# A change to a kernel

A Trainium2 kernel in Tile. Each change is traced through the code before it is run; then its result is given, and at the end why.

## The reference

~~~python
import jax, jax.numpy as jnp
from jax import lax
import numpy as np
D_MODEL = 1024
BATCH = 1
SEQ = 2048
DEPTH = 1
N_ATTN_HEADS = 8
HEAD_DIM = 64
ATTN_WIDTH = N_ATTN_HEADS * HEAD_DIM
DILATED_PATTERNS = ((128, 1), (512, 4), (2048, 16))
SPAN = 128
MAX_DILATION = 16
PAD_MULT = MAX_DILATION * SPAN
LRU_WIDTH = D_MODEL // 2
N_LRU_BLOCKS = 8
LRU_BLOCK = LRU_WIDTH // N_LRU_BLOCKS
CONV_WIDTH = 4
LRU_C = 8.0
MIX_WIDTH = ATTN_WIDTH + LRU_WIDTH
IN_WIDTH = 3 * ATTN_WIDTH + 2 * LRU_WIDTH
D_FF = 4 * D_MODEL
NORM_EPS = 1e-6
kernel_name = "hybrid_dilated_attn_rglru_block"
def rms_norm(x, g):
    xf = x.astype(jnp.float32)
    y = xf * lax.rsqrt(jnp.mean(xf * xf, axis=-1, keepdims=True) + NORM_EPS)
    return (y * g.astype(jnp.float32)).astype(x.dtype)
def dilated_branch(q, k, v, window, dilation):
    b, sp, h, dh = q.shape
    span = window // dilation
    nb = sp // (dilation * span)
    def split(t):
        return t.reshape(b, nb, span, dilation, h, dh).transpose(0, 3, 4, 1, 2, 5)
    def with_prev(t):
        prev = jnp.pad(t, ((0, 0), (0, 0), (0, 0), (1, 0), (0, 0), (0, 0)))[:, :, :, :-1]
        return jnp.concatenate([prev, t], axis=4)
    qb = split(q)
    kb = with_prev(split(k))
    vb = with_prev(split(v))
    s = jnp.einsum('bchnqd,bchnkd->bchnqk', qb, kb,
                   preferred_element_type=jnp.float32) * (HEAD_DIM ** -0.5)
    qi = jnp.arange(span)[:, None]
    kj = jnp.arange(2 * span)[None, :]
    dist = span + qi - kj
    blk = jnp.arange(nb)[:, None, None]
    valid = (dist >= 0) & (dist <= span) & ((blk > 0) | (kj >= span))
    s = jnp.where(valid, s, -jnp.inf)
    mx = jnp.max(s, axis=-1, keepdims=True)
    p = jnp.exp(s - mx)
    den = jnp.sum(p, axis=-1)
    o = jnp.einsum('bchnqk,bchnkd->bchnqd', p, vb.astype(jnp.float32)) / den[..., None]
    lse = mx[..., 0] + jnp.log(den)
    o = o.transpose(0, 3, 4, 1, 2, 5).reshape(b, sp, h, dh)
    lse = lse.transpose(0, 3, 4, 1, 2).reshape(b, sp, h)
    return o, lse
def dilated_attention(q, k, v):
    b, s, h, dh = q.shape
    sp = -(-s // PAD_MULT) * PAD_MULT
    pad = ((0, 0), (0, sp - s), (0, 0), (0, 0))
    qp, kp, vp = jnp.pad(q, pad), jnp.pad(k, pad), jnp.pad(v, pad)
    outs, lses = [], []
    for window, dilation in DILATED_PATTERNS:
        o, l = dilated_branch(qp, kp, vp, window, dilation)
        outs.append(o)
        lses.append(l)
    wts = jax.nn.softmax(jnp.stack(lses, axis=0), axis=0)
    o = jnp.einsum('pbsh,pbshd->bshd', wts, jnp.stack(outs, axis=0))
    return o[:, :s].astype(q.dtype)
def causal_depthwise_conv(x, w, bias):
    c = x.shape[-1]
    y = lax.conv_general_dilated(x, w[:, None, :].astype(x.dtype), window_strides=(1,),
                                 padding=[(CONV_WIDTH - 1, 0)],
                                 dimension_numbers=('NWC', 'WIO', 'NWC'),
                                 feature_group_count=c)
    return y + bias.astype(x.dtype)
def rg_lru(x, w_r, b_r, w_i, b_i, lam):
    b, s, c = x.shape
    xf = x.astype(jnp.float32)
    xb = xf.reshape(b, s, N_LRU_BLOCKS, LRU_BLOCK)
    r = jax.nn.sigmoid(jnp.einsum('bsnc,ncd->bsnd', xb, w_r.astype(jnp.float32)).reshape(b, s, c)
                       + b_r.astype(jnp.float32))
    i = jax.nn.sigmoid(jnp.einsum('bsnc,ncd->bsnd', xb, w_i.astype(jnp.float32)).reshape(b, s, c)
                       + b_i.astype(jnp.float32))
    log_a = -LRU_C * r * jax.nn.softplus(-lam.astype(jnp.float32))
    a = jnp.exp(log_a)
    u = jnp.sqrt(-jnp.expm1(2.0 * log_a)) * (i * xf)
    def combine(left, right):
        a_l, h_l = left
        a_r, h_r = right
        return a_l * a_r, a_r * h_l + h_r
    _, h = lax.associative_scan(combine, (a, u), axis=1)
    return h.astype(x.dtype)
def hybrid_mixer(h, w_in, conv_w, conv_b, w_r, b_r, w_i, b_i, lam, w_out):
    b, s, _ = h.shape
    z = h @ w_in
    q, k, v, xr, gr = jnp.split(
        z, [ATTN_WIDTH, 2 * ATTN_WIDTH, 3 * ATTN_WIDTH, 3 * ATTN_WIDTH + LRU_WIDTH], axis=-1)
    shp = (b, s, N_ATTN_HEADS, HEAD_DIM)
    attn = dilated_attention(q.reshape(shp), k.reshape(shp), v.reshape(shp)).reshape(b, s, ATTN_WIDTH)
    xr = causal_depthwise_conv(xr, conv_w, conv_b)
    rec = rg_lru(xr, w_r, b_r, w_i, b_i, lam) * jax.nn.gelu(gr)
    return jnp.concatenate([attn.astype(h.dtype), rec.astype(h.dtype)], axis=-1) @ w_out
def squared_relu_mlp(h, w1, w2):
    a = jax.nn.relu(h @ w1)
    return (a * a) @ w2
def setup_inputs(seed: int = 0) -> dict:
    key = jax.random.key(seed)
    ks = jax.random.split(key, 20)
    f32 = jnp.float32
    def gain(k):
        return 1.0 + 0.05 * jax.random.normal(k, (DEPTH, D_MODEL), f32)
    u = jax.random.uniform(ks[10], (DEPTH, LRU_WIDTH), f32, 0.9, 0.999)
    a0 = u ** (1.0 / LRU_C)
    lru_lambda = jnp.log(a0) - jnp.log1p(-a0)
    return {
        "x": jax.random.normal(ks[0], (BATCH, SEQ, D_MODEL), f32),
        "mix_norm_pre": gain(ks[1]),
        "mix_norm_post": gain(ks[2]),
        "mlp_norm_pre": gain(ks[3]),
        "mlp_norm_post": gain(ks[4]),
        "w_in": jax.random.normal(ks[5], (DEPTH, D_MODEL, IN_WIDTH), f32) * D_MODEL ** -0.5,
        "conv_w": jax.random.normal(ks[6], (DEPTH, CONV_WIDTH, LRU_WIDTH), f32) * CONV_WIDTH ** -0.5,
        "conv_b": 0.01 * jax.random.normal(ks[7], (DEPTH, LRU_WIDTH), f32),
        "w_rgate": jax.random.normal(ks[8], (DEPTH, N_LRU_BLOCKS, LRU_BLOCK, LRU_BLOCK), f32) * LRU_BLOCK ** -0.5,
        "b_rgate": 0.01 * jax.random.normal(ks[9], (DEPTH, LRU_WIDTH), f32),
        "w_igate": jax.random.normal(ks[11], (DEPTH, N_LRU_BLOCKS, LRU_BLOCK, LRU_BLOCK), f32) * LRU_BLOCK ** -0.5,
        "b_igate": 0.01 * jax.random.normal(ks[12], (DEPTH, LRU_WIDTH), f32),
        "lru_lambda": lru_lambda,
        "w_out": jax.random.normal(ks[13], (DEPTH, MIX_WIDTH, D_MODEL), f32) * MIX_WIDTH ** -0.5,
        "w_ff_in": jax.random.normal(ks[14], (DEPTH, D_MODEL, D_FF), f32) * D_MODEL ** -0.5,
        "w_ff_out": jax.random.normal(ks[15], (DEPTH, D_FF, D_MODEL), f32) * D_FF ** -0.5,
    }
def reference(x, mix_norm_pre, mix_norm_post, mlp_norm_pre, mlp_norm_post, w_in, conv_w, conv_b,
              w_rgate, b_rgate, w_igate, b_igate, lru_lambda, w_out, w_ff_in, w_ff_out):
    for l in range(DEPTH):
        h = rms_norm(x, mix_norm_pre[l])
        m = hybrid_mixer(h, w_in[l], conv_w[l], conv_b[l], w_rgate[l], b_rgate[l],
                         w_igate[l], b_igate[l], lru_lambda[l], w_out[l])
        x = x + rms_norm(m, mix_norm_post[l])
        h = rms_norm(x, mlp_norm_pre[l])
        x = x + rms_norm(squared_relu_mlp(h, w_ff_in[l], w_ff_out[l]), mlp_norm_post[l])
    return x
_drawn_inputs = setup_inputs
def setup_inputs(seed=0):
    import zlib
    import numpy as np
    out = dict(_drawn_inputs(seed))
    spreads = {}
    factors = {'b_rgate': 30.511, 'b_igate': 23.993}
    for name, (base, spread) in spreads.items():
        noise = np.random.default_rng([zlib.crc32(name.encode()), seed]).standard_normal(out[name].shape)
        drawn = base * np.exp(spread * noise) if base else spread * noise
        out[name] = __import__('jax').numpy.asarray(drawn.astype(out[name].dtype))
    for name, factor in factors.items():
        out[name] = (out[name] * factor).astype(out[name].dtype)
    return out
~~~

## The kernel

This version passes the check below. Parts that the changes do not touch are left out, as marked.

~~~python
import collections
import contextlib
import numpy as np
import concourse.bass as bass
import concourse.tile as tile
from concourse import mybir
F32 = mybir.dt.float32
F32R = mybir.dt.float32r
AF = mybir.ActivationFunctionType
ALU = mybir.AluOpType
PSUM = bass.MemoryType.PSUM
DRAM = bass.MemoryType.DRAM
P = 128
S = 2048
D = 1024
KT = D // P
TB = 512
NTB = S // TB
HD = 64
NP = 4
NQ = S // P
DFF = 4096
HT = 1024
FT = DFF // P
FC = 2
NC = 4
MR = P // NC
NBH = HT // TB
NQH = HT // P
SQ2PI = 0.7978845608028654
EPS = 1e-6
NEG = -1.0e30
def f32(ap):
    return ap.bitcast(F32)
def by_residue(ap):
    return ap.rearrange("p (c m) -> p c m", c=NC)
def in_time(ap):
    return ap.rearrange("p (m c) -> p c m", c=NC)
def split(nc, hi, lo, src, lo_eng=None):
    return (nc.scalar.copy(out=hi, in_=src),
            (lo_eng or nc.vector).tensor_tensor(out=lo, in0=src, in1=f32(hi), op=ALU.subtract))
def rsqrt_mean(nc, pool, ss, k, name, eps, e=None):
# ... lines 43 to 58 left out
    else:
        v.tensor_scalar(out=t, in0=t, scalar1=1.5, scalar2=None, op0=ALU.add)
        v.tensor_tensor(out=r, in0=t, in1=r0, op=ALU.mult)
    return r
def sumsq(nc, p, acc, src, name):
    junk = p.tile([P, src.shape[-1]], mybir.dt.bfloat16, tag="junk", bufs=1, name=f"junk_{name}")
    nc.scalar.activation(out=junk, in_=src, func=AF.Square, accum_out=acc)
# ... lines 66 to 80 stand in the diff
        for half in range(2):
            k0 = half * (KT // 2)
            raw = (px or self.pa).tile([P, KT // 2, P], F32, tag="wraw", bufs=6 if px else 2, name=f"wraw{hf}_{ct}_{half}")
            nc.sync.dma_start(out=raw, in_=self.w_in[ct, :, k0:k0 + KT // 2, :])
            split(nc, hi[:, k0:k0 + KT // 2, :], lo[:, k0:k0 + KT // 2, :], raw, lo_eng=lo_eng or self.lo)
        return hi, lo
# ... lines 87 to 89 left out
        lo = p.tile([P, KT, P], F32R, tag="wL", bufs=4, name=f"wL0_{ct}")
        raws = [p.tile([P, KT // 2, P], F32, tag="wraw", bufs=6, name=f"wraw0_{ct}_{i}") for i in range(2)]
        jobs = list(START)
# ... lines 93 to 100 left out
    def load_norm(self, tb, px=None):
# ... lines 102 to 111 left out
                    t = self.pa.tile([P, TB], F32, tag="t512", bufs=3, name=f"xn{tb}_{j}_{i}")
# ... lines 113 to 116 left out
        self.norm[tb] = rsqrt_mean(nc, p, ss[:, 0, :], n, f"x{tb}", self.cst["eps"], nc.gpsimd if px else None)
    def load_x(self, tb, px=None, also=None):
        nc, p = self.nc, self.p
        cs = slice(tb * TB, (tb + 1) * TB)
# ... lines 121 to 143 left out
    def spread_norm(self, tb):
        nc, p, r = self.nc, self.p, self.norm[tb]
        pbc = self.bank("X", f"pbc{tb}")
        for j in range(TB // P):
            dg = self.pa.tile([P, P], F32, tag="dg", bufs=2, name=f"dg{tb}_{j}")
            nc.vector.tensor_scalar(out=dg, in0=self.cst["ident"], scalar1=r[:, j:j + 1], scalar2=None, op0=ALU.mult)
            nc.tensor.matmul(pbc[:, j * P:(j + 1) * P], self.cst["ones"], dg, start=True, stop=True)
        bcast = p.tile([P, TB], F32, tag="bc", bufs=2, name=f"bc{tb}")
        nc.scalar.copy(out=bcast, in_=pbc)
        self.bc[tb % NBH] = bcast
    def product(self, hf, ct, w, b, tag="P"):
        hi, lo = w
        pe = self.nc.tensor
        z = self.bank(tag, f"z{hf}_{ct}_{b}")
        for k in range(KT):
            hh, hl = self.h[b][k]
# ... lines 160 to 206 stand in the diff
        self.cw = p.tile([P, 4, 4], F32, tag="cw", name="cw")
        nc.gpsimd.dma_start(out=self.cw, in_=conv_w)
        vec = self.vec = {}
        for nm, a in (("cb", conv_b), ("br", b_r), ("bi", b_i), ("lam", lam)):
            vec[nm] = p.tile([P, 4], F32, tag=f"vec_{nm}", name=f"vec_{nm}")
            nc.gpsimd.dma_start(out=vec[nm], in_=a)
        self.bd = {}
# ... lines 214 to 218 left out
        nl, ab, e, q, q2, hs = [p.tile([P, 4], F32, tag=f"sp{i}", name=f"sp{i}") for i in range(6)]
# ... lines 220 to 231 left out
        v.scalar_tensor_tensor(out=hs, in0=hs, scalar=2.0, in1=nl, op0=ALU.mult, op1=ALU.add)
        self.ncs = p.tile([P, 4], F32, tag="ncs", name="ncs")
        self.pcs = p.tile([P, 4], F32, tag="pcs", name="pcs")
        v.tensor_scalar(out=self.ncs, in0=hs, scalar1=-4.0, scalar2=None, op0=ALU.mult)
# ... lines 236 to 297 stand in the diff
    nc = tc.nc
    v, s, g, pe = nc.vector, nc.scalar, nc.gpsimd, nc.tensor
    ident = cst["ident"]
    NK = (hf + 1) * HT
    NX = 2 * (hf + 1)
    mask_a = p.tile([P, 2 * P], F32, tag="mask_a", name=f"mask_a{hf}")
    nc.sync.dma_start(out=mask_a, in_=mask_a_d)
    mask_b = p.tile([P, NX * P], F32, tag="mask_b", name=f"mask_b{hf}")
# ... lines 306 to 320 left out
        tags, bufs, n = (("thA", "tlA"), 1, n) if part == "A" else (("thB", "tlB"), 2, n)
# ... lines 322 to 324 left out
        s.copy(out=t, in_=o[HD:P, :])
        v.tensor_tensor(out=dst, in0=o[0:HD, :].rearrange(pat, **kw), in1=t.rearrange(pat, **kw), op=ALU.add)
    def softmax_rows(st, u, cols, sp, sm, parts, mask, name):
# ... lines 328 to 335 left out
            mx = st[:, 0, u, cols[0]:cols[0] + len(parts)]
        v.tensor_scalar(out=neg, in0=mx, scalar1=-1.0, scalar2=None, op0=ALU.mult)
        def exps(parts=list(parts)):
# ... lines 339 to 347 stand in the diff
        qs = pw.tile([P, HT], F32R, tag="w", bufs=WB, name=f"qs{n_}") if hf else p.tile([P, HT], F32R, tag="qs", bufs=2, name=f"qs{n_}")
        if px:
            kh, kl = [px.tile([P, NK], F32R, tag="r", bufs=4, name=f"k{x}{n_}") for x in "hl"]
# ... lines 351 to 353 left out
        qa = (pw or p).tile([P, HT], F32R, tag="w" if hf else "qa", bufs=WB if hf else 1, name=f"qa{n_}")
        yield qs, kh, kl, vb, qa
        nc.sync.dma_start(out=f32(qs), in_=f32(scr["q"][hf][pr][u].rearrange("a c t -> c a t")))
# ... lines 357 to 364 stand in the diff
                nc.sync.dma_start(out=f32(t[:, x * HT:(x + 1) * HT]), in_=f32(twice(scr["k"][x][pr][u, a])))
                yield
        for x in range(hf + 1):
            if x:
# ... lines 369 to 376 stand in the diff
        na = pj.tile([P, HT], F32, tag="na", bufs=1 + hf, name=f"na{n_}")
        nb = pj.tile([P, HT], F32, tag="nb", bufs=1 + hf, name=f"nb{n_}")
        return st, na, nb
    def values_a(pr):
        n_ = f"{hf}_{pr}"
        va = p.tile([P, NQH + hf, 2 * P], F32R, tag="va", bufs=1, name=f"va{n_}")
        if hf:
            nc.sync.dma_start(out=f32(va[:, 0, :]), in_=f32(scr["v"][0][pr][TB:HT, :].rearrange("(c n m) d -> c m n d", c=NC, m=MR)[:, :, 3]))
        for c in range(NC):
            cs = slice(c * MR, (c + 1) * MR)
            for i in range(NBH):
                t0 = i * TB + c * P
                (g if hf else nc.sync).dma_start(out=f32(va[cs, hf + 4 * i:hf + 4 * i + 4, :]),
                                                 in_=f32(scr["v"][hf][pr][t0:t0 + P, :].rearrange("(n m) d -> m n d", m=MR)))
        return va
    def units(pr):
        env = {}
# ... lines 394 to 401 stand in the diff
                if u not in env:
                    env["l", u] = head_loads(pr, u)
                    env[u] = next(env["l", u])
                for _ in env["l", u]:
                    if not rest:
# ... lines 407 to 449 left out
            def values():
                th, tl = loc["p"]
                o = bank("o", f"oA{n_}_{b}")
                keys = [(4 * b + j, (2 * j + 1) * P, min(2 * j + 3, 8) * P) for j in (0, 2, 1, 3)]
                keys.insert(2, (4 * b - 1, 0, P))
                keys = [k for k in keys if k[0] + hf >= 0]
                for i, (kb, c0, c1) in enumerate(keys):
                    j = c0 // (2 * P)
                    dst = o[:, j * P:j * P + c1 - c0]
                    for x in (th, tl):
                        pe.matmul(dst, env["va"][:, kb + hf, ud], x[:, c0:c1], start=(i == 0 and x is th),
                                  stop=(i == len(keys) - 1 and x is tl))
                fold(runs(env["na"])[row, b], o, "p (n c m) -> p n c m", c=NC, m=MR)
# ... lines 463 to 519 left out
        todo = []
        for u in range(2):
            todo += [part_a(u, b) for b in range(NBH)] + [part_b(u, c) for c in range(NC)]
        def ending():
            return join(pr, env["st"], env["na"], env["nb"])
        return todo, ending, [head(u) for u in range(2)]
    def join(pr, st, na, nb):
# ... lines 527 to 560 left out
        def weights(b):
            cc = (pw or p).tile([P, 2, TB], F32, tag="w" if hf else "co", bufs=WB if hf else 1, name=f"co{hf}_{pr}_{b}")
            for i in range(2):
                for u in range(2):
# ... lines 565 to 572 stand in the diff
                yield
                weights(b)
                if hf and not amid:
                    weights(1)
                for _ in range(5 if amid else 0):
                    yield
            cc = ccs[b]
            e.tensor_tensor(out=na[:, cs], in0=na[:, cs], in1=cc[:, 0], op=ALU.mult)
            if amid:
                yield
            e.tensor_tensor(out=nb[:, cs], in0=nb[:, cs], in1=cc[:, 1], op=ALU.mult)
            if amid:
# ... lines 585 to 604 stand in the diff
GB = 6
SB = 4
BANKS = {"P": 2, "X": 1, "B": 2, "T": 2, "O": 1}
RINGS = {"A": "PPX", "C": "TTO"}
class Shared:
    def __init__(self, pg, bank):
        self.pg, self.bank = pg, bank
    def r(self, name, shape=(P, 4, TB)):
        return self.px.tile(list(shape), F32, tag="r", bufs=RB, name=name)
    def w(self, name, shape=(P, D)):
        return self.px.tile(list(shape), F32, tag="w", bufs=WB, name=name)
    def pair(self, name, shape):
        return [self.pg.tile(list(shape), F32R, tag=f"f{x}", bufs=GB, name=f"{name}{x}") for x in "HL"]
    def s(self, name, shape, dt=F32):
        return self.pg.tile(list(shape), dt, tag="s", bufs=SB, name=name)
def split_there(nc, hi, lo, lo_eng=None):
# ... lines 621 to 623 left out
    wo = {}
    for k in reversed(order):
        wo[k] = [p.tile([P, D], F32R, tag=f"wo{x}{k}", name=f"wo{x}{hf}_{k}") for x in "HL"]
    for k in order:
        hi, lo = wo[k]
# ... lines 629 to 636 left out
    def __init__(self, nc, p, name, bufs=4):
        self.nc, self.st = nc, p.tile([P, 7], F32, tag="nm", bufs=bufs, name=f"nm_{name}")
        self.first, self.second = self.st[:, 0:1], self.st[:, 1:2]
# ... lines 640 to 654 left out
    for g0 in range(0, KT, 4):
        n = f"{hf}_{t}_{g0}"
        hi, lo = sh.pair(f"m{n}", (P, 4, P))
        k0 = order[g0]
# ... lines 659 to 665 left out
        self.nc, self.sh, self.p, self.scr, self.hf, self.wo, self.order, self.x = tc.nc, sh, p, scr, hf, wo, order, x
        self.ahead = self.load(0)
        self.gb = []
        for n, src in (("2", g2), ("3", g3)):
# ... lines 670 to 672 left out
    def product(self, t, i, mx):
        pe, order = self.nc.tensor, self.order
        o = self.sh.bank("AC"[i], f"m{self.hf}_{t}_{i}")
        ds = slice(i * TB, (i + 1) * TB)
        for k in order:
            (mh, ml), (wh, wl) = mx[k], self.wo[k]
            pe.matmul(o, mh, wh[:, ds], start=(k == order[0]), stop=False)
            pe.matmul(o, mh, wl[:, ds], start=False, stop=False)
            pe.matmul(o, ml, wh[:, ds], start=False, stop=(k == order[-1]))
        return o
    def load(self, t):
        tt = self.hf * NQH + t
        xt = self.sh.w(f"xt{tt}")
        self.nc.sync.dma_start(out=xt, in_=self.x[tt * P:(tt + 1) * P, :])
        return xt
    def finish(self, t, m):
        nc, sh = self.nc, self.sh
# ... lines 690 to 696 left out
        x2 = sh.w(f"x2_{tt}")
        s.activation(out=x2[:, half[0]], in_=m[0], func=AF.Square, accum_out=n1.first)
        n1.half()
        last = s.activation(out=x2[:, half[1]], in_=m[1], func=AF.Square, accum_out=n1.second)
# ... lines 701 to 708 left out
        self.stored = nc.gpsimd.dma_start(out=self.scr["x2"][tt], in_=x2)
# ... lines 710 to 730 left out
        self.nc, self.sh, self.hf, self.H = nc, sh, hf, {}
# ... lines 732 to 737 left out
    def split(self, b, src, cs, e=None):
        return split(self.nc, self.H[b][0][:, :, cs], self.H[b][1][:, :, cs], src[:, :, cs], lo_eng=e)
# ... lines 740 to 742 left out
        th, c = divmod(t, TB // P)
        cs = slice(c * P, (c + 1) * P)
# ... lines 745 to 763 left out
        (b11, t3), (b21, _) = self.R
# ... lines 765 to 767 left out
        (t2, _), (t4, b22) = self.R
# ... lines 769 to 787 left out
        def load(f):
            if hf and j < 2:
                return None, None
            t = place[j] if f == 0 and j < 2 else sh.w(f"w1r{n}_{f}", (P, KT, P))
            nc.sync.dma_start(out=t, in_=w1[2 * j + f])
            return t[:, 0:KH], t[:, KH:KT]
# ... lines 794 to 803 left out
        def product(o, m, start):
            hi, lo = f[m]
            bh, bl = H[RIGHT[m]]
            for k in range(KH):
                pe.matmul(o, hi[:, k], bh[:, k], start=start and k == 0, stop=False, skip_group_check=True)
                pe.matmul(o, hi[:, k], bl[:, k], start=False, stop=False, skip_group_check=True)
                pe.matmul(o, lo[:, k], bh[:, k], start=False, stop=k == KH - 1, skip_group_check=True)
# ... lines 811 to 843 left out
        s.copy(out=z11, in_=a)
# ... lines 845 to 848 left out
        s.copy(out=z12, in_=a)
# ... lines 850 to 852 left out
        s.copy(out=z22, in_=a)
# ... lines 854 to 879 left out
    todo = list(range(NJ))
# ... lines 881 to 891 left out
def mlp_out(tc, sh, p, cst, scr, hf, w2, g4, out):
# ... lines 893 to 899 left out
    left, right = slice(0, TB), slice(TB, D)
    def factors(m, j):
        parts = load(m, j)
        for hi, lo in parts:
# ... lines 904 to 909 left out
        for x, src in (("a", scr["a"][hf][j][:, SCR[m]]),
                       ("b", scr["w2"][j][:, plain[m]] if m in plain else scr["b"][j][:, SCR_B[m]])):
# ... lines 912 to 921 left out
    def product(o, t, j, fs, fresh):
        ah, al, bh, bl = fs
        ts = slice(t * P, (t + 1) * P)
        pe.matmul(o, ah[:, ts], bh, start=fresh and j == 0, stop=False, skip_group_check=True)
        pe.matmul(o, ah[:, ts], bl, start=False, stop=False, skip_group_check=True)
        pe.matmul(o, al[:, ts], bh, start=False, stop=j == NJ - 1, skip_group_check=True)
    def take(m, t, o):
        lo, hi = y[t], y[n4 + t]
        dst = {1: lo[:, left], 2: lo[:, left], 6: hi[:, left], 4: hi[:, left], 7: hi[:, right], 5: hi[:, right],
               3: lo[:, right]}[m]
# ... lines 932 to 936 left out
        g4b.append(p.tile([P, D], F32, tag="g4b", name=f"g4b{hf}"))
# ... lines 938 to 940 left out
        x2 = sh.w(f"x2e{tt}")
# ... lines 942 to 971 left out
        x2 = load_x2(tt)
# ... lines 973 to 987 left out
        made, jobs = {}, []
# ... lines 989 to 1026 left out
    ahead = [factors(order[0], j) for j in range(3)]
    yield
    for m, then in zip(order, (*order[1:], None)):
# ... lines 1030 to 1036 left out
        last = m == order[-1]
# ... lines 1038 to 1054 left out
        for t in range(n4):
            if last:
                for j in range(NJ // 2, NJ):
                    product(o[t], t, j, fs[j - NJ // 2], fresh)
                    yield
                finish_right(t, o[t], *ends[t])
                continue
            take(m, t, o[t])
# ... lines 1063 to 1075 stand in the diff
    for pr in range(NP):
        parts, ending, load = units(pr)
        todo += [[*x, None] for x in parts]
        todo[-1][-1] = ending
# ... lines 1080 to 1086 stand in the diff
        fill(2, f())
    for k, (_, turn, values, ending) in enumerate(todo):
        ahead = todo[k + 1][0] if k + 1 < len(todo) else [lambda: None] * 2
        early = k % n < 4 and loads
# ... lines 1091 to 1108 stand in the diff
LEAD = 4
NJ = FT // 2
KH = KT // 2
ORDER2 = (1, 6, 5, 3, 2, 7, 4), (1, 2, 6, 7, 5, 4, 3)
START = ((0, 0, 2), (1, 2, 4), (3, 4, 8))
def trunk(tc, x, xT, g1, g2, g3, g4, w_in, conv_w, conv_b, w_r, b_r, w_i, b_i, lam, w_out, w1, w2,
# ... lines 1115 to 1117 left out
    def sb(name, side):
        return tc.tile_pool(name=name, bufs=1, side=side, reuse_waits="tile")
# ... lines 1120 to 1123 left out
        tc.tile_pool(name="cst", bufs=1, side="left") as c,
        tc.tile_pool(name="scr", bufs=1, space=DRAM) as d,
    ):
        cst = {}
        cst["ident"] = c.tile([P, P], F32, name="ident")
# ... lines 1129 to 1140 left out
        scr = {
            "q": halves([2, 2, HD, HT], F32R, NP, "q"),
            "k": halves([2, 2, HD, HT], F32R, NP, "k"),
            "v": halves([HT, 2 * P], F32R, NP, "v"),
            "co": halves([2, 2, HT], F32, NP, "co"),
            "mix": [d.tile([KT, P, HT], F32, name=f"smix{hf}") for hf in range(2)],
            "x2": [d.tile([P, D], F32, name=f"sx2{i}") for i in range(S // P)],
# ... lines 1148 to 1153 left out
        per = contextlib.ExitStack()
        banks = per.enter_context(pp("banks", "left"))
        turn = collections.Counter()
        def bank(tag, name):
            if tag in RINGS:
                turn[tag] += 1
                tag = RINGS[tag][turn[tag] % 3 - 1]
            return banks.tile([P, TB], F32, tag=tag, bufs=BANKS[tag], name=name)
        wst = contextlib.ExitStack()
        def load_wo(hf, between=lambda: None):
            return load_w_out(tc, wst.enter_context(sb(f"wo{hf}", "right")), scr["wout"], hf, order, cst, between)
        with contextlib.ExitStack() as st:
# ... lines 1166 to 1171 left out
            with sb("x0", "right") as px:
# ... lines 1173 to 1176 left out
                w[17] = pj.load_w(0, 17, nc.gpsimd, px)
                pj.spread_norm(0)
                pj.load_x(1, px)
                pj.load_norm(1, px)
                pj.spread_norm(1)
# ... lines 1182 to 1224 stand in the diff
            with contextlib.ExitStack() as st:
                F = Factors(nc, sh, hf, st.enter_context(sb(f"hA{hf}", "left")))
                h2 = {}
                po = st.enter_context(sb(f"op{hf}", "left"))
                with contextlib.nullcontext():
                    place = [po.tile([P, 4, TB], F32, name="place1")] if hf else [
# ... lines 1231 to 1244 left out
                    F.tiles(st.enter_context(sb(f"hB{hf}", "right")), F.LATE)
# ... lines 1246 to 1267 left out
        with per, tc.manual_schedule(engines={mybir.EngineType.PE}):
            end = half(0, wo, ready)
            with sb("y0", "left") as p:
                rest = mlp_out(tc, sh, p, cst, scr, 0, w2, g4, out)
                next(rest)
                run_all(end)
# ... lines 1274 to 1280 stand in the diff
                    ready = [mix_columns(nc, sh, scr, 1, order, t) for t in range(2)]
            end = half(1, wo, ready)
            with sb("y1", "left") as p:
                rest = mlp_out(tc, sh, p, cst, scr, 1, w2, g4, out)
# ... lines 1285 to 1295 stand in the diff
    run = np.arange(P).reshape(MR, NC).T.reshape(-1)
    dist = run[:, None] + P - np.concatenate([run, run + P])[None, :]
    mask_a = np.where((dist >= 0) & (dist <= P), 0.0, NEG).astype(np.float32)
    dist = np.arange(P)[:, None] + 3 * P - np.arange(4 * P)[None, :]
    mult = ((dist >= 0) & (dist <= P)) * 1 + ((dist >= 0) & (dist % 4 == 0))
    mask_b = np.where(mult > 0, np.log(np.maximum(mult, 1)), NEG).astype(np.float32)
    i = np.arange(P)[:, None]
    sel = np.concatenate([i // MR == np.arange(NC), i % MR == np.arange(MR)], axis=1).astype(np.float32)
    return np.eye(P, dtype=np.float32), sel, mask_a, mask_b
# ... lines 1305 to 1308 left out
    ident, sel, mask_a, mask_b = _constants()
# ... lines 1310 to 1322 left out
def kernel(**inputs):
# ... lines 1324 to 1327 left out
    for i, a in enumerate(_layout(inputs)):
        a = np.ascontiguousarray(a)
        arrays[f"in_{i}_dram"] = a
        args.append(nc.dram_tensor(f"in_{i}_dram", a.shape, mybir.dt.from_np(a.dtype), kind="ExternalInput").ap())
# ... lines 1332 to 1336 left out
~~~

## The check

Each version is built for the chip and then run in the instruction-level simulator with its race detector on. The run must end, and the outputs must be finite and agree with the reference within bounds. A version can fail by a data race, a semaphore race, a deadlock, NaN or inf, wrong values, a read of memory that it has not written, or a refusal by the build. The simulator fills memory that was never written with NaN and refuses most reads of bytes that still belong to an earlier tile. Tile gives a tile its slot at its first write; tiles of one tag take their slots in the order in which the code first writes them, while other ready work may be reordered; a deadlock over slots is found when the kernel is built.

## Change 1, to the kernel above

~~~diff
--- before.py
+++ after.py
@@ -66,15 +66,11 @@
 class Project:
     def __init__(self, tc, p, pa, pl, bank, cst, scr, x, xT, g1, w_in):
         self.tc, self.nc, self.p, self.pa, self.bank, self.cst, self.scr = tc, tc.nc, p, pa, bank, cst, scr
-        self.x, self.xT, self.w_in, self.pl, self.norm, self.ahead = x, xT, w_in, pl, {}, {}
-        self.h, self.bc, self.lo = [None] * NBH, [None] * NBH, tc.nc.gpsimd
+        self.x, self.xT, self.w_in, self.pl, self.norm = x, xT, w_in, pl, {}
+        self.h, self.bc, self.lo, self.due = [None] * NBH, [None] * NBH, tc.nc.gpsimd, []
         self.g1 = p.tile([P, KT], F32, tag="g1", name="g1_sb")
         self.g1_d = g1
-    def load_ahead(self, hf, ct):
-        self.ahead[hf, ct] = self.load_w(hf, ct)
     def load_w(self, hf, ct, lo_eng=None, px=None):
-        if (hf, ct) in self.ahead:
-            return self.ahead.pop((hf, ct))
         nc, p = self.nc, px or self.p
         hi = p.tile([P, KT, P], F32R, tag="wH", bufs=4 if px else 2, name=f"wH{hf}_{ct}")
         lo = p.tile([P, KT, P], F32R, tag="wL", bufs=4 if px else 2, name=f"wL{hf}_{ct}")
@@ -160,47 +156,74 @@
             pe.matmul(z, hi[:, k, :], hh, start=(k == 0), stop=False)
             pe.matmul(z, hi[:, k, :], hl, start=False, stop=False)
             pe.matmul(z, lo[:, k, :], hh, start=False, stop=(k == KT - 1))
-        return z
-    def qkv(self, hf, pr):
+            yield z
+    def stored(self, kind, hf, pr, b, z):
         nc, p, scr = self.nc, self.p, self.scr
         v, pe = nc.vector, nc.tensor
-        last = hf == 0 and pr == NP - 1
-        steps = [(k, b) for k in range(3) for b in range(NBH)]
-        if last:
-            steps = [(0, 0), (0, 1), (1, 0), (2, 0), (1, 1), (2, 1)]
-        elif hf and pr == FIRST:
-            steps = [(0, 0), (1, 0), (0, 1), (1, 1), (2, 0), (2, 1)]
-        ws = {}
-        for kind, b in steps:
-                ct = 4 * kind + pr
-                if kind not in ws:
-                    ws[kind] = self.load_w(hf, ct)
-                w = ws[kind]
-                cs = slice(b * TB, (b + 1) * TB)
-                z = self.product(hf, ct, w, b)
-                zn = self.pa.tile([P, TB], F32, tag="t512", bufs=3, name=f"zn{hf}_{ct}_{b}")
-                if kind == 0:
-                    v.scalar_tensor_tensor(out=zn, in0=z, scalar=HD ** -0.5, in1=self.bc[b], op0=ALU.mult,
-                                           op1=ALU.mult)
-                else:
-                    v.tensor_tensor(out=zn, in0=z, in1=self.bc[b], op=ALU.mult)
-                if kind < 2:
-                    zh = self.pa.tile([P, TB], F32R, tag="zh", bufs=1, name=f"zh{hf}_{ct}_{b}")
-                    zl = self.pa.tile([P, TB], F32R, tag="zl", bufs=1, name=f"zl{hf}_{ct}_{b}")
-                    self.cst["pool"] = split(nc, zh, zl, zn, lo_eng=self.lo)[1]
-                    dst = scr["q" if kind == 0 else "k"][hf][pr]
-                    for u in range(2):
-                        nc.sync.dma_start(out=f32(dst[u, 0, :, cs]), in_=f32(zh[u * HD:(u + 1) * HD, :]))
-                        nc.sync.dma_start(out=f32(dst[u, 1, :, cs]), in_=f32(zl[u * HD:(u + 1) * HD, :]))
-                else:
-                    pt = self.bank("X", f"vt{hf}_{ct}_{b}")
-                    for j in range(TB // P):
-                        pe.transpose(pt[:, j * P:(j + 1) * P], zn[:, j * P:(j + 1) * P], self.cst["ident"])
-                    ptv = pt.rearrange("p (n h c) -> p n h c", h=2, c=HD)
-                    vs = self.pa.tile([P, TB // P, 2, 2, HD], F32R, tag="vst", bufs=1, name=f"vs{hf}_{ct}_{b}")
-                    split(nc, vs[:, :, :, 0, :], vs[:, :, :, 1, :], ptv)
-                    nc.sync.dma_start(out=f32(scr["v"][hf][pr][cs, :].rearrange("(n p) c -> p n c", p=P)),
-                                      in_=f32(vs.rearrange("p n u a c -> p n (u a c)")))
+        n = f"{hf}_{kind}{pr}_{b}"
+        cs = slice(b * TB, (b + 1) * TB)
+        zn = self.pa.tile([P, TB], F32, tag="t512", bufs=3, name=f"zn{n}")
+        if kind == "q":
+            v.scalar_tensor_tensor(out=zn, in0=z, scalar=HD ** -0.5, in1=self.bc[b], op0=ALU.mult, op1=ALU.mult)
+        else:
+            v.tensor_tensor(out=zn, in0=z, in1=self.bc[b], op=ALU.mult)
+        if kind != "v":
+            zh = self.pa.tile([P, TB], F32R, tag="zh", bufs=1, name=f"zh{n}")
+            zl = self.pa.tile([P, TB], F32R, tag="zl", bufs=1, name=f"zl{n}")
+            self.cst["pool"] = split(nc, zh, zl, zn, lo_eng=self.lo)[1]
+            dst = scr[kind][hf][pr]
+            for u in range(2):
+                nc.sync.dma_start(out=f32(dst[u, 0, :, cs]), in_=f32(zh[u * HD:(u + 1) * HD, :]))
+                nc.sync.dma_start(out=f32(dst[u, 1, :, cs]), in_=f32(zl[u * HD:(u + 1) * HD, :]))
+            return
+        def turned():
+            pt = self.bank("X", f"vt{n}")
+            for j in range(TB // P):
+                pe.transpose(pt[:, j * P:(j + 1) * P], zn[:, j * P:(j + 1) * P], self.cst["ident"])
+            ptv = pt.rearrange("p (n h c) -> p n h c", h=2, c=HD)
+            vs = self.pa.tile([P, TB // P, 2, 2, HD], F32R, tag="vst", bufs=1, name=f"vs{n}")
+            split(nc, vs[:, :, :, 0, :], vs[:, :, :, 1, :], ptv)
+            nc.sync.dma_start(out=f32(scr["v"][hf][pr][cs, :].rearrange("(n p) c -> p n c", p=P)),
+                              in_=f32(vs.rearrange("p n u a c -> p n (u a c)")))
+        self.after(2, turned)
+    def after(self, n, fn):
+        self.due.append([n, fn])
+    def passed(self):
+        for d in self.due:
+            d[0] -= 1
+        now = [d for d in self.due if d[0] <= 0]
+        self.due = [d for d in self.due if d[0] > 0]
+        for _, fn in now:
+            fn()
+    def stream(self, jobs, between):
+        first = {"q": 0, "k": 4, "v": 8, "x": 12, "g": 16}
+        jobs = [(int(t[0]), [(t[i], int(t[i + 1])) for i in range(1, len(t), 2)]) for t in jobs.split()]
+        tiles = [(hf, kind, i) for hf, ts in jobs for kind, i in ts]
+        loaded = {}
+        def load():
+            if tiles:
+                hf, kind, i = tiles.pop(0)
+                loaded[hf, kind, i] = self.load_w(hf, first[kind] + i)
+        load()
+        for hf, ts in jobs:
+            for b in range(NBH):
+                for kind, i in ts:
+                    if b == 0:
+                        load()
+                    between(hf, kind, i, b)
+                    for n, last in enumerate(self.product(hf, first[kind] + i, loaded[hf, kind, i], b)):
+                        self.passed()
+                        if n < KT - 1:
+                            yield
+                    if kind in "qkv":
+                        self.stored(kind, hf, i, b, last)
+                    elif kind == "x":
+                        self.convolved(hf, i, b, last, 7)
+                    else:
+                        self.gated(hf, i, b, last)
+                    yield
+        while self.due:
+            self.passed()
     def recurrent_consts(self, conv_w, conv_b, w_r, b_r, w_i, b_i, lam):
         nc, p = self.nc, self.pl
         v, s, g = nc.vector, nc.scalar, nc.gpsimd
@@ -236,62 +259,86 @@
         v.tensor_scalar(out=self.pcs, in0=hs, scalar1=4.0, scalar2=None, op0=ALU.mult)
         for nm in ("br", "bi"):
             v.tensor_scalar(out=vec[nm], in0=vec[nm], scalar1=0.5, scalar2=None, op0=ALU.mult)
+        self.xc = {}
         self.tail = p.tile([P, 4, 3], F32, tag="tail", name="tail")
         v.memset(self.tail, 0.0)
         self.state = p.tile([P, 4], F32, tag="state", name="state")
         v.memset(self.state, 0.0)
-    def recurrent(self, hf, cs, w=None, px=None):
-        w = w or {k + c: self.load_w(hf, k + c, px=px) for c in cs for k in (12, 16)}
+    def recurrent(self, hf, cs, w, px):
+        def whole(steps):
+            for z in steps:
+                pass
+            return z
         for b in range(NBH):
             for c in cs:
-                self.recurrent_block(hf, c, b, w[12 + c], w[16 + c], px)
-    def recurrent_block(self, hf, c, b, wx, wg, px):
-        nc, p, vec = self.nc, px if px and c % 2 else self.pl, self.vec
-        v, s, g, pe = nc.vector, nc.scalar, nc.gpsimd, nc.tensor
+                self.convolved(hf, c, b, whole(self.product(hf, 12 + c, w[12 + c], b, "B")), 0, px)
+                self.gated(hf, c, b, whole(self.product(hf, 16 + c, w[16 + c], b, "T")), px)
+    def convolved(self, hf, c, b, zx, wait, px=None):
+        nc, p = self.nc, px if px and c % 2 else self.pl
+        v, s = nc.vector, nc.scalar
         n = f"{hf}_{c}_{b}"
-        t0 = hf * HT + b * TB
-        zx = self.product(hf, 12 + c, wx, b, "B" if px else "P")
         xr = p.tile([P, TB + 3], F32, tag="xr", bufs=1, name=f"xr{n}")
-        v.tensor_copy(out=xr[:, 0:3], in_=self.tail[:, c, :])
+        s.copy(out=xr[:, 0:3], in_=self.tail[:, c, :])
         v.tensor_tensor(out=in_time(xr[:, 3:TB + 3]), in0=by_residue(zx), in1=by_residue(self.bc[b]), op=ALU.mult)
-        v.tensor_copy(out=self.tail[:, c, :], in_=xr[:, TB:TB + 3])
+        s.copy(out=self.tail[:, c, :], in_=xr[:, TB:TB + 3])
         xc = p.tile([P, TB], F32, tag="xc", bufs=2 if p is self.pl else 1, name=f"xc{n}")
-        self.cst["pool"] = g.tensor_scalar(out=xc, in0=xr[:, 3:TB + 3], scalar1=self.cw[:, c, 3:4],
-                                           scalar2=vec["cb"][:, c:c + 1], op0=ALU.mult, op1=ALU.add)
+        s.activation(out=xc, in_=xr[:, 3:TB + 3], func=AF.Identity, scale=self.cw[:, c, 3:4],
+                     bias=self.vec["cb"][:, c:c + 1])
         for t in (2, 1, 0):
             v.scalar_tensor_tensor(out=xc, in0=xr[:, t:t + TB], scalar=self.cw[:, c, t:t + 1], in1=xc,
                                    op0=ALU.mult, op1=ALU.add)
+        self.xc[c, b] = xc
+        if not wait:
+            self.opened(hf, c, b, p, px)
+        else:
+            self.after(wait, lambda: self.opened(hf, c, b, p, px))
+    def opened(self, hf, c, b, p, px):
+        nc, vec, xc = self.nc, self.vec, self.xc[c, b]
+        v, s, pe = nc.vector, nc.scalar, nc.tensor
+        n = f"{hf}_{c}_{b}"
         pr = self.bank("X", f"pr{n}")
         pe.matmul(pr, self.bd["r"][:, c, :], xc, start=True, stop=True)
-        pi = self.bank("O" if px else "X", f"pi{n}")
-        pe.matmul(pi, self.bd["i"][:, c, :], xc, start=True, stop=True)
         r = p.tile([P, TB], F32, tag="lr", bufs=1, name=f"r{n}")
         s.activation(out=r, in_=pr, func=AF.Tanh, scale=0.5, bias=vec["br"][:, c:c + 1])
-        i = p.tile([P, TB], F32, tag="li", bufs=1, name=f"i{n}")
-        s.activation(out=i, in_=pi, func=AF.Tanh, scale=0.5, bias=vec["bi"][:, c:c + 1])
-        th = p.tile([P, TB], F32, tag="lt", bufs=1, name=f"th{n}")
-        s.activation(out=th, in_=r, func=AF.Tanh, scale=self.pcs[:, c:c + 1], bias=self.pcs[:, c:c + 1])
-        s.activation(out=r, in_=r, func=AF.Exp, scale=self.ncs[:, c:c + 1], bias=self.ncs[:, c:c + 1])
-        a2 = p.tile([P, TB], F32, tag="la", bufs=1, name=f"a2{n}")
-        v.tensor_tensor(out=a2, in0=r, in1=r, op=ALU.mult)
-        v.scalar_tensor_tensor(out=th, in0=a2, scalar=1.0, in1=th, op0=ALU.add, op1=ALU.mult)
-        s.activation(out=th, in_=th, func=AF.Sqrt, scale=0.25)
-        v.scalar_tensor_tensor(out=i, in0=i, scalar=1.0, in1=xc, op0=ALU.add, op1=ALU.mult)
-        v.tensor_tensor(out=i, in0=i, in1=th, op=ALU.mult)
-        v.tensor_tensor_scan(out=xc, data0=r, data1=i, initial=self.state[:, c:c + 1], op0=ALU.mult, op1=ALU.add)
-        v.tensor_copy(out=self.state[:, c:c + 1], in_=xc[:, TB - 1:TB])
-        zg = self.product(hf, 16 + c, wg, b, "T" if px else "P")
+        def rest():
+            pi = self.bank("O" if px else "X", f"pi{n}")
+            pe.matmul(pi, self.bd["i"][:, c, :], xc, start=True, stop=True)
+            i = p.tile([P, TB], F32, tag="li", bufs=1, name=f"i{n}")
+            s.activation(out=i, in_=pi, func=AF.Tanh, scale=0.5, bias=vec["bi"][:, c:c + 1])
+            th = p.tile([P, TB], F32, tag="lt", bufs=1, name=f"th{n}")
+            s.activation(out=th, in_=r, func=AF.Tanh, scale=self.pcs[:, c:c + 1], bias=self.pcs[:, c:c + 1])
+            s.activation(out=r, in_=r, func=AF.Exp, scale=self.ncs[:, c:c + 1], bias=self.ncs[:, c:c + 1])
+            a2 = p.tile([P, TB], F32, tag="la", bufs=1, name=f"a2{n}")
+            s.activation(out=a2, in_=r, func=AF.Square)
+            v.scalar_tensor_tensor(out=th, in0=a2, scalar=1.0, in1=th, op0=ALU.add, op1=ALU.mult)
+            s.activation(out=th, in_=th, func=AF.Sqrt, scale=0.25)
+            v.scalar_tensor_tensor(out=i, in0=i, scalar=1.0, in1=xc, op0=ALU.add, op1=ALU.mult)
+            v.tensor_tensor(out=i, in0=i, in1=th, op=ALU.mult)
+            v.tensor_tensor_scan(out=xc, data0=r, data1=i, initial=self.state[:, c:c + 1], op0=ALU.mult, op1=ALU.add)
+            v.tensor_copy(out=self.state[:, c:c + 1], in_=xc[:, TB - 1:TB])
+        if px:
+            rest()
+        else:
+            self.after(2, rest)
+    def gated(self, hf, c, b, zg, px=None):
+        nc, p, xc = self.nc, px if px and c % 2 else self.pl, self.xc[c, b]
+        v, s = nc.vector, nc.scalar
+        n = f"{hf}_{c}_{b}"
         gr = p.tile([P, TB], F32, tag="gr", bufs=1, name=f"gr{n}")
         v.tensor_tensor(out=gr, in0=zg, in1=self.bc[b], op=ALU.mult)
         ge = p.tile([P, TB], F32, tag="ge", bufs=1, name=f"ge{n}")
-        g.tensor_tensor(out=ge, in0=gr, in1=gr, op=ALU.mult)
-        g.tensor_scalar(out=ge, in0=ge, scalar1=0.044715, scalar2=1.0, op0=ALU.mult, op1=ALU.add)
-        g.tensor_tensor(out=ge, in0=ge, in1=gr, op=ALU.mult)
-        s.activation(out=ge, in_=ge, func=AF.Tanh, scale=SQ2PI)
+        s.activation(out=ge, in_=gr, func=AF.Square)
+        v.scalar_tensor_tensor(out=ge, in0=ge, scalar=1.0 / 0.044715, in1=gr, op0=ALU.add, op1=ALU.mult)
+        s.activation(out=ge, in_=ge, func=AF.Tanh, scale=SQ2PI * 0.044715)
         v.scalar_tensor_tensor(out=ge, in0=ge, scalar=1.0, in1=gr, op0=ALU.add, op1=ALU.mult)
-        v.scalar_tensor_tensor(out=by_residue(ge), in0=by_residue(ge), scalar=0.5, in1=in_time(xc), op0=ALU.mult,
-                               op1=ALU.mult)
-        nc.gpsimd.dma_start(out=scr_cols(self.scr["mix"][hf][4 + c], b), in_=ge)
+        def ends():
+            v.scalar_tensor_tensor(out=by_residue(ge), in0=by_residue(ge), scalar=0.5, in1=in_time(xc), op0=ALU.mult,
+                                   op1=ALU.mult)
+            nc.gpsimd.dma_start(out=scr_cols(self.scr["mix"][hf][4 + c], b), in_=ge)
+        if px:
+            ends()
+        else:
+            self.after(5, ends)
 def scr_cols(t, b):
     return t[:, b * TB:(b + 1) * TB]
 def attention(tc, p, bank, cst, scr, hf, mask_a_d, mask_b_d, pj, pw=None, px=None):
@@ -339,9 +386,7 @@
             for j, (c0, w) in enumerate(parts):
                 s.activation(out=sm[:, c0:c0 + w], in_=sm[:, c0:c0 + w], func=AF.Exp, bias=neg[:, j:j + 1],
                              accum_out=st[:, 1, u, cols[j]:cols[j] + 1])
-        if hf:
-            return exps
-        exps()
+        return exps
     def head_loads(pr, u):
         n_ = f"{hf}_{2 * pr + u}"
         ud = slice(u * P, (u + 1) * P)
@@ -357,8 +402,6 @@
         def by_runs():
             for i in range(NBH):
                 v.tensor_copy(out=qa[:, i * TB:(i + 1) * TB].rearrange("p (n c m) -> p n c m", c=NC, m=MR), in_=runs(qs)[:, i])
-        if not hf:
-            by_runs()
         yield
         for a, t in ((0, kh), (1, kl)):
             for x in range(hf + 1):
@@ -369,8 +412,7 @@
                 yield
             nc.sync.dma_start(out=f32(vb[:, x * NQH:(x + 1) * NQH, :]),
                               in_=f32(scr["v"][x][pr].rearrange("(g p) d -> p g d", p=P)[:, :, ud]))
-        if hf:
-            by_runs()
+        by_runs()
     def pair_loads(pr):
         n_ = f"{hf}_{pr}"
         st = {k: pj.tile([P, 2, 2, NQH], F32, tag=f"st{k}", bufs=2, name=f"st{k}{n_}") for k in "AB"}
@@ -394,8 +436,6 @@
         def pair_env():
             if not env:
                 env["st"], env["na"], env["nb"] = pair_loads(pr)
-                if not hf:
-                    env["va"] = values_a(pr)
         def head(u):
             def get(rest=True):
                 pair_env()
@@ -565,8 +605,8 @@
                     dma(out=cc[u * HD:(u + 1) * HD, i],
                         in_=scr["co"][hf][pr][i, u:u + 1, b * TB:(b + 1) * TB].partition_broadcast(HD))
             ccs.append(cc)
-        amid = hf and pr < NP - 1
-        e = v if amid else g
+        amid = pr < NP - 1
+        e = v if hf and amid else g
         for b in range(NBH):
             cs = slice(b * TB, (b + 1) * TB)
             if len(ccs) == b:
@@ -585,20 +625,7 @@
                 yield
             e.tensor_tensor(out=na[:, cs], in0=na[:, cs], in1=nb[:, cs], op=ALU.add)
             nc.gpsimd.dma_start(out=scr["mix"][hf][pr][:, cs], in_=na[:, cs])
-    def pair(pr):
-        todo, ending, _ = units(pr)
-        for scores, turn, values in todo:
-            if len(turn) == 2:
-                for f, t in zip(scores, turn):
-                    f()
-                    t()
-            else:
-                for f in scores + turn:
-                    f()
-            values()
-        for _ in ending():
-            pass
-    return units if hf else pair
+    return units
 SMB = (3, 4)
 WB = 5
 RB = 4
@@ -1063,13 +1090,15 @@
             if m == 4:
                 for _ in finish(n4 + t):
                     pass
-def interleave(units, rest):
+def interleave(units, rest, begin, gaps, pause=0):
     ends = []
     def fill(n, then=None):
         for i in range(n):
             next(rest, None)
             if i == 0 and then:
                 then()
+        if not n and then:
+            then()
         if ends and next(ends[0], True):
             ends.pop(0)
     todo, loads = [], []
@@ -1080,7 +1109,7 @@
         loads += load
     n = len(todo) // len(loads)
     for _ in range(8):
-        fill(FIRSTFILL // 8)
+        fill(begin // 8)
         loads[0](False)
     loads.pop(0)
     for f in todo[0][0]:
@@ -1091,18 +1120,20 @@
         if early:
             loads[0](False)
         turn[0]()
-        fill(2)
-        fill(2, ahead[0]())
+        fill(gaps[0])
+        fill(gaps[1], ahead[0]())
         if early:
             loads[0](False)
             if k % n == 3:
                 loads.pop(0)
-        turn[1]()
-        fill(2)
-        fill(1 if k + n >= len(todo) else 2 - k % 2, ahead[1]())
+        if len(turn) > 1:
+            turn[1]()
+        fill(gaps[2])
+        fill(gaps[3 + k % 2] if k + n < len(todo) else gaps[5], ahead[1]())
         values()
         if ending:
             ends.append(ending())
+            fill(pause)
     while ends:
         fill(1)
 FIRSTFILL = 32
@@ -1182,43 +1213,38 @@
                 pj.recurrent(0, (0, 1), w, px)
                 pj.load_norm(2, px)
                 pj.load_norm(3, px)
-            products = [(t[0], *map(int, t[1:])) for t in f"{ORDER} {BETWEEN} {LATER}".split() if t[0] in "qr"]
             copies = [(scr["wout"][k], w_out[k]) for k in order]
             for j in range(NJ):
                 copies += [(scr["w2"][j][:, 0], w2[2 * j][:, 0:TB]),
                            (scr["w2"][j][:, 1:3], w2[2 * j + 1].rearrange("p (a d) -> p a d", a=2))]
-            def run(steps):
-                for kind, *arg in [(t[0], *map(int, t[1:])) for t in steps.split()]:
-                    if kind == "q":
-                        pj.qkv(*arg)
-                    elif kind == "r":
-                        pj.recurrent(arg[0], (arg[1],))
-                    elif kind == "a":
-                        attend(*arg)
-                    else:
-                        pj.load_x(*arg)
-                        pj.spread_norm(*arg)
-                    n = 8 if kind == "r" and arg[0] else 1 if len(copies) > 2 * NJ else 0
-                    with tc.issue_after(cst["pool"].ins):
-                        for dst, src in copies[:n]:
-                            nc.gpsimd.dma_start(out=dst, in_=src)
-                    del copies[:n]
-                    if kind in "qr":
-                        products.pop(0)
-                        if products:
-                            nxt, hf, i = products[0]
-                            pj.load_ahead(hf, i if nxt == "q" else 12 + i)
+            def between(hf, kind, i, b):
+                if (hf, kind, i, b) in NEWX:
+                    n = NEWX[hf, kind, i, b]
+                    pj.load_x(n)
+                    pj.spread_norm(n)
+                if "pool" not in cst:
+                    return
+                with tc.issue_after(cst["pool"].ins):
+                    for dst, src in copies[:1 if len(copies) > 2 * NJ else 2]:
+                        nc.gpsimd.dma_start(out=dst, in_=src)
+                del copies[:1 if len(copies) > 2 * NJ else 2]
             place = {"S": ("B", "B"), "pT": ("T", "T"), "o": ("O", "T")}
-            with sb("at0", "right") as pa:
-                attend = attention(tc, pa, lambda k, n: bank(place[k][0], n), cst, scr, 0, mask_a, mask_b, pa)
-                run(ORDER)
-            pg = per.enter_context(sb("g2", "right"))
-            sh = Shared(pg, bank)
-            run(BETWEEN)
-            lst.close()
-            wo = load_wo(0)
-            pj.lo = nc.vector
-            run(LATER)
+            with tc.manual_schedule(engines={mybir.EngineType.PE}):
+                steps = pj.stream(JOBS, between)
+                for _ in range(8 * AHEADJOBS):
+                    next(steps)
+                with sb("at0", "right") as pa:
+                    interleave(attention(tc, pa, lambda k, n: bank(place[k][0], n), cst, scr, 0, mask_a, mask_b, pa), steps,
+                               16, (2, 2, 2, 0, 1, 0), 10)
+                for _ in range(REST):
+                    next(steps)
+                pg = per.enter_context(sb("g2", "right"))
+                sh = Shared(pg, bank)
+                lst.close()
+                wo = load_wo(0)
+                pj.lo = nc.vector
+                for _ in steps:
+                    pass
             ready = [mix_columns(nc, sh, scr, 0, order, t) for t in range(2)]
         sh.px = per.enter_context(sb("px", "left"))
         def half(hf, wo, mx):
@@ -1274,7 +1300,7 @@
                 with sb("at1", "right") as pa:
                     with tc.manual_schedule(engines={mybir.EngineType.Activation, mybir.EngineType.DVE, mybir.EngineType.SP}):
                         interleave(attention(tc, pa, lambda k, n: bank(place[k][1], n), cst, scr, 1, mask_a, mask_b, p,
-                                             sh.px, sh.px), rest)
+                                             sh.px, sh.px), rest, FIRSTFILL, (2, 2, 2, 2, 1, 1))
                 wo = load_wo(1, lambda: [next(rest, None) for _ in range(4)])
                 run_all(rest)
                 with tc.issue_after(cst["load"].ins):
@@ -1285,11 +1311,12 @@
                 next(rest)
                 run_all(end)
                 run_all(rest)
-FIRST = 0
 SH = 2
-ORDER = "q00 r02 q01 a0 r03 q02 a1 q03 x2 x3 a2 q10 a3"
-BETWEEN = "r10 r11 r12 r13"
-LATER = "q11 q12 q13"
+JOBS = ("0q0 0k0 0v0 0x2 0g2 0q1 0k1 0v1 0q2 0k2 0v2 0x3 0q3 0g3 0k3v3 1x0q0 1g0 1k0 1x1 1v0 1g1 1x2 1g2 1x3 1g3 "
+        "1q1 1k1 1v1 1q2 1k2 1v2 1q3 1k3 1v3")
+NEWX = {(0, "k", 3, 1): 2, (1, "x", 0, 0): 3}
+AHEADJOBS = 10
+REST = 0
 def _by_residue(t):
     return t.reshape(NTB, P, NC, -1).transpose(0, 2, 1, 3).reshape(t.shape)
 def _constants():
~~~

### Trace

1. Hunks in order.
   - `Project`: `load_ahead` goes and `due` comes.
   - `product` becomes a generator that yields per k.
   - `qkv` becomes `stored`, with a deferred `turned` (bank X, tag `vst`). `after`, `passed` and `stream` are new.
   - The recurrent block splits into `convolved`, `opened`, `rest`, `gated` and `ends` (tags xr, xc, lr, li, lt, la, gr, ge). Some GpSimd and DVE operations move to ScalarE.
   - `attention`: `exps` is always deferred, `by_runs` moves to the end of the loads, `values_a` leaves `pair_env`, and `amid` also holds for hf=0.
   - `interleave` gains `begin`, `gaps` and `pause`.
   - The driver now runs under PE manual schedule with `JOBS`, `NEWX` and `AHEADJOBS`.

2. Generator. `product` yields z eight times. `stream` yields on n<7 and once after the consumer, so one product is 8 nexts and 8 `passed()` calls. `last` is z after the stop matmul. `whole` in `recurrent` returns the same z, and "B" and "T" land on `tag`. The z bank (P, 2 slots) is read right after its last matmul. Matmuls that `passed()` inserts go to other banks, so no zero region of z is touched.

3. Parsing `0k3v3` gives k3b0, v3b0, k3b1, v3b1. `NEWX[(0,"k",3,1)]=2` replaces `h[0]` and `bc[0]` before k3b1. v3b0 was the last hf=0 user, and its `zn` was already traced. `(1,"x",0,0):3` replaces `h[1]` after v3b1. Both `turned` closures read only `zn`, not `bc`. The half change is correct.

4. Weight ring, wH/wL bufs=2. At v3b0 `load()` asks for a third tile, 1x0, while k3 and v3 still serve b=1. Its first write waits for k3b1's matmuls. Those need k3, `h[1]` and a P bank, none of which depends on 1x0. ACT and Pool are not manual here, so the waiting split closes no cycle.

5. Can a deferred LRU piece overtake? For x2, then g2, counted in passes after convolved b0:
   - opened b0 at 7, convolved b1 at 8, rest b0 at 9;
   - opened b1 at 15, gated b0 at 16, rest b1 at 17;
   - ends b0 at 21, gated b1 at 24, ends b1 at 29.

   `lr` with one slot: r(b0) is last read at 9 and r(b1) is written at 15. `ge` with one slot: last read at 21, next written at 24. `rest` comes before `ends`, so xc holds the scan result by then, and `state` goes b0 then b1. `after` called inside `fn` appends to the already rebuilt `self.due`, so it survives.

6. xc has two slots. Tightest is 1g1 to 1x2: ends of g1b1 comes 5 passes after its product and convolved x2b0 comes 8 after. For `1x0q0`, x0b0 and x0b1 are followed by g0, and x1 comes only after k0. No third xc is needed while two are live.

7. Arithmetic. `(gr² + 1/0.044715)*gr`, scaled by `SQ2PI*0.044715`, equals SQ2PI·gr·(1+0.044715·gr²). `AF.Identity` with scale cw and bias cb equals the old mult and add, since the ScalarE form is func(scale·in+bias) with [P,1] operands. `Square` replaces r*r. GpSimd touches no PSUM.

8. Does attention read q, k or v scratch before the stream has traced its store? Before `interleave`, 80 nexts complete ten products: q0 k0 v0 x2 g2. `begin`=16 adds q1, giving 96. Units: 12 per pair, 48 in all, 8 heads, n=6. The two `fill(2, f())` before unit 0 draw 4, an even unit draws 6, an odd one 7 (6 in the last six units), and each pair end 10.
   - Pair 1 loads start at k=6: 96+4+39=139 nexts. v1b1 is product 16 (128), turned at 130. Closed.
   - Pair 2 at k=18: 96+4+117+10=227. v2b1 is product 22, turned at 178. Closed.
   - Pair 3 at k=30: 96+4+195+20=315. v3b1 is product 32, turned at 258. Closed.

9. `lst.close()`. Products of x and g end at number 54, that is 432 nexts; `ends` of g3b1 fires at 437. By the end of attention at least 96+4+273+36+40=449 nexts are drawn, so with REST=0 no closure writes a closed LRU tile. The stream totals 72 products, and the final `while self.due` flushes the last v.

10. Head prefetch at hf=0 with qa bufs=1. The generator needs four calls: q, kh, kl, then vb with `by_runs`. The fourth falls in the second early call of k%6=1. By then `ahead` has traced both part-A scores of the current head. If qa serves part A, which the (n c m) layout suggests, its readers stand earlier. The readers themselves are left out. kh and kl slots may wait on the current head's remaining matmuls, and those do not need the next head's tiles.

11. na and nb have bufs=1 at hf=0, and `join` is now spread out. After k=11, `fill(10)` advances it once, and unit 12 has four fills (also with n=0), so five advances precede `values()` of unit 12. The fold there writes na(1) and must wait for na(0), holding bank O. Does join(0) need a PE instruction behind that? The printed later part is `weights` DMAs and GpSimd multiplies and adds, with no PE. Its first part (lines 527 to 560) is left out. If that has PE work, nine advances are traced before unit 13's values, the next O user. On the printed lines this is a stall, not a cycle.

12. Unit shape. `len(turn) > 1` covers hf=0 units with one turn, and the two scores are both exponentiated before turn[0]. `ahead[1]` needs two scores; the builder of that list is left out. sm has SMB[0]=3 slots: unit k's remaining half plus unit k+1's halves fit. `values_a` must be called on a left-out line.

13. Phase 1. `gaps` (2,2,2,2,1,1) gives 2 for even k, 1 for odd and 1 at the tail, as before. `fill(0)` after an ending advances join once more, right after its inputs are traced.

14. Copies. 8 single steps then 16 double steps empty the list in about 24 `between` calls, long before `load_wo(0)`. Slice and `del` use the same length.

15. Space: no pool gains buffers, and PSUM stays at 2+1+2+2+1=8 banks.

16. Weighing. No printed line yields a failure. The riskiest new access is the na(1) write behind the drawn-out join(0), with PE in fixed order. It is closed by join's printed tail using only DMA and GpSimd. The next riskiest, scratch reads, is closed by the counts in step 8. A deadlock in unseen lines is the main residual. The forecast is a pass.

Verdict before the run: it passes the check (chance of passing: 75 in 100).

### Result

The version passed the check.

## Why change 1 passed

A near version produced NaN or inf:

~~~text
NonfiniteError: sv1_3_94 has 32768 nan elements, 100%
~~~

From that version to this one:

~~~diff
--- before.py
+++ after.py
@@ -223,4 +223,6 @@
                         self.gated(hf, i, b, last)
                     yield
+        while self.due:
+            self.passed()
     def recurrent_consts(self, conv_w, conv_b, w_r, b_r, w_i, b_i, lam):
         nc, p = self.nc, self.pl
~~~

The easiest break is the last deferred call of the stream. `stored` no longer writes a v block at once: `self.after(2, turned)` leaves the transposes and the store to `scr["v"]` until two more `passed()` calls. `passed()` runs only inside a later product. `JOBS` ends in `1v3`, so after product 72 of 72 (v3, b=1) no product follows, and the driver's `for _ in steps: pass` only exhausts the generator.

The line that holds is `while self.due:` with `self.passed()`, at the end of `stream`. It drains the queue before the generator ends.

The near version differs only by that loop. There `turned` for hf=1, pr=3, b=1 is never traced, so rows 512 to 1023 of that DRAM tile are never stored. The message names `sv1_3_94`, which matches v, half 1, pair 3, and 32768 elements all NaN. That is 128 × 256, the size of one `scr["v"][hf][pr][t0:t0 + P, :]` read in `values_a`; that this is the reader is likely, since the message names no instruction.

Every earlier v block is followed by another product. Only the last needs the flush. The deciding rule comes from the code, that a queued closure runs only if `passed()` is called again, and from the check's rule that unwritten memory holds NaN.

On a chip. No chip run of this version is shown, and a pass in the simulator leaves that open.

The trace in hindsight. The forecast was right. Step 9 decided it: "The stream totals 72 products, and the final `while self.due` flushes the last v". Recounted: 32 products up to v3b1 of half 0, 54 up to the last g, 72 in all, and draws of 96+4+273+36+40=449 against 437. The totals 139, 227 and 315 against 130, 178 and 258 also hold. Step 16 ranked the na(1) write as riskiest and not the flush. The pass settles for the check the doubts of step 11 (lines 527 to 560), step 12 (the score list, `sm` slots, the call of `values_a`) and the `qa` readers in step 10, all of which rested on left-out lines or a guess.

To carry over. When a store is moved into a queue that only later loop steps drain, find the last item queued and check that a flush runs after it and before any reader of those bytes.
